# A change to a kernel

A Trainium2 kernel in Tile. Each change is traced through the code before it is run; then its result is given, and at the end why.

## The inputs

From the reference program:

~~~python
D_MODEL = 1024
BATCH = 1
SEQ = 256
DEPTH = 2
RET_HEADS = 4
RET_DK = 64
RET_DV = 128
RET_CHUNK = 128
ROPE_BASE = 10000.0
POOL_GROUPS = 4
POOL_DIM = 128
POOL_WINDOWS = (2, 4, 8, 16)
GDN_HEADS = 4
GDN_DK = 128
GDN_DV = 128
GDN_CONV = 4
GDN_CHUNK = 64
BRANCH_W = 512
N_BRANCH = 3
MOE_GROUPS = 4
MOE_EXPERTS_PER_GROUP = 4
MOE_TOP_K = 2
MOE_HIDDEN = 512
N_EXPERTS = MOE_GROUPS * MOE_EXPERTS_PER_GROUP
DEEPNORM_ALPHA = (2 * DEPTH) ** 0.25
DEEPNORM_BETA = (8 * DEPTH) ** -0.25
LN_EPS = 1e-5
RMS_EPS = 1e-6
IN_SIZES = (RET_HEADS * RET_DK, RET_HEADS * RET_DK, RET_HEADS * RET_DV, RET_HEADS * RET_DV,
            POOL_GROUPS * POOL_DIM,
            GDN_HEADS * GDN_DK, GDN_HEADS * GDN_DK, GDN_HEADS * GDN_DV, GDN_HEADS * GDN_DV,
            GDN_HEADS, GDN_HEADS,
            N_BRANCH * D_MODEL)
IN_COLS = sum(IN_SIZES)
kernel_name = "hybrid_retention_pool_gdn_hiermoe_deepnorm"
~~~

The reference program's inputs, by name, type and shape:

~~~text
x: float32 [1, 256, 1024]
w_in: float32 [2, 1024, 7176]
pool_w: float32 [2, 4, 128, 128]
pool_scale: float32 [2, 512]
conv_w: float32 [2, 4, 1536]
A_log: float32 [2, 4]
dt_bias: float32 [2, 4]
gdn_norm_w: float32 [2, 128]
w_branch: float32 [2, 3, 512, 1024]
w_out: float32 [2, 1024, 1024]
ln1_g: float32 [2, 1024]
ln1_b: float32 [2, 1024]
router_coarse_w: float32 [2, 1024, 4]
router_coarse_b: float32 [2, 4]
router_fine_w: float32 [2, 1024, 16]
router_fine_b: float32 [2, 16]
w_gate: float32 [2, 16, 1024, 512]
w_up: float32 [2, 16, 1024, 512]
w_down: float32 [2, 16, 512, 1024]
ln2_g: float32 [2, 1024]
ln2_b: float32 [2, 1024]
~~~

## The kernel

This version passes the check below. Parts that the changes do not touch are left out, as marked.

~~~python
import math
from contextlib import ExitStack
import numpy as np
import concourse.bass as bass
import concourse.tile as tile
from concourse import mybir
from concourse._compat import with_exitstack
F32 = mybir.dt.float32
F32R = mybir.dt.float32r
I32 = mybir.dt.int32
BF16 = mybir.dt.bfloat16
AF = mybir.ActivationFunctionType
ALU = mybir.AluOpType
AX = mybir.AxisListType
ET = mybir.EngineType
PSUM = bass.MemoryType.PSUM
P = 128
T = 256
D = 1024
DEPTH = 2
ALPHA = (2 * DEPTH) ** 0.25
LN_EPS = 1e-5
RMS_EPS = 1e-6
WINDOWS = (2, 4, 8, 16)
SLOTS = 32
NE = 16
BIG = 1e30
COL = {"rqk": 0, "rv": 512, "rg": 1024, "pu": 1536, "gq": 2048, "gk": 2560, "gv": 3072, "gz": 3584,
       "ba": 4096, "gate": 4104}
GROUPS = (0, 2, 1, 3)
CONST = {}
CONST_W = 0
# ... lines 33 to 36 left out
FIRST_W = CONST["tri"][0]
# ... lines 38 to 47 left out
    def put(name, a):
        o, w = CONST[name]
        c[:, o:o + w] = np.asarray(a, np.float64).reshape(P, w)
# ... lines 51 to 64 left out
        cnt = np.minimum(t + 1, w)
# ... lines 66 to 84 left out
def trunk(ctx: ExitStack, tc: tile.TileContext, x, w_in, pool_w, pool_scale, conv_w, A_log, dt_bias, gdn_norm_w,
# ... lines 86 to 89 left out
    cpool = ctx.enter_context(tc.tile_pool(name="cpool", bufs=1))
    pool = ctx.enter_context(tc.tile_pool(name="pool", bufs=1))
    pa = ctx.enter_context(tc.tile_pool(name="pa", bufs=4, space=PSUM))
    pt = ctx.enter_context(tc.tile_pool(name="pt", bufs=3, space=PSUM))
    pg_ = ctx.enter_context(tc.tile_pool(name="pg", bufs=1, space=PSUM))
    uid = [0]
    def mk(shape, tag, dt=F32, bufs=1, pool_=None):
        uid[0] += 1
        return (pool_ or pool).tile(shape, dt, tag=tag, name=f"{tag}_{uid[0]}", bufs=bufs)
    def ps_a():
        return mk([P, 512], "a", bufs=4, pool_=pa)
    turn = [0]
    def ps_t():
        turn[0] += 1
        if turn[0] > 0 and turn[0] % 4 == 0:
            return mk([P, 512], "g", bufs=1, pool_=pg_)
        return mk([P, 512], "t", bufs=3, pool_=pt)
    def ps4():
        return ps_t().rearrange("p (h i) -> p h i", h=4)
    def ps2():
        return ps_t().rearrange("p (h i) -> p h i", h=2)
    def page(tag, dt=F32, bufs=1, n=1024):
        return mk([P, n], tag, dt, bufs)
    def h4(t):
        return t.rearrange("p (h i) -> p h i", h=4)
    def bh4(t):
        return t.rearrange("p (b h i) -> p b h i", b=2, h=4)
    def dump(name, ap):
        if name in dbg:
            nc.gpsimd.dma_start(dbg[name], ap)
    def small(tag, shape, dt=F32, bufs=1):
        return mk(shape, "s_" + tag, dt, bufs)
    xt = cpool.tile([P, 2, D], F32, name="xt")
    cst = cpool.tile([P, DENSE_0], F32, name="cst")
# ... lines 124 to 127 left out
    R = [mk([P, 2048], f"R{i}") for i in range(5)]
    Mb = [mk([P, 2048], f"M{i}") for i in range(10)]
    T16 = mk([P, 2048], "T16")
    toks = [T16[:, 0:1024], T16[:, 1024:2048]]
    whs, wls = [], []
    def nxt(slots):
        slots.append(slots.pop(0))
        return slots[-1]
    def slots(dt):
        return [mk([P, 2048], n, dt) for n in ("X1", "X2", "W0", "W1")]
    def C(name):
        o, w = CONST[name]
        if o < DENSE_0:
            return cst[:, o:o + w]
        if o < DENSE_1:
            return Mb[8][:, o - DENSE_0:o - DENSE_0 + w]
        return Mb[9][:, o - DENSE_1:o - DENSE_1 + w]
    ident, lt, maskd, tri, ones = C("ident"), C("lt"), C("maskd"), C("tri"), C("ones")
    sel8, selr, sel4 = C("sel8"), C("selr"), C("sel4")
    mlev = C("mlev").rearrange("p (l i) -> p l i", l=6)
    iota = C("iota")
# ... lines 149 to 153 left out
    chan = cpool.tile([P, 104], F32, name="chan")
    trib = cpool.tile([P, P], BF16, name="trib")
    onesb = cpool.tile([P, P], BF16, name="onesb")
    def load_prep():
        nc.sync.dma_start(cst[:, FIRST_W:], consts[:, FIRST_W:DENSE_0])
        prep = page("zs", bufs=2, n=512)
        nc.sync.dma_start(prep[0:96, 0:P], conv_w.rearrange("l i (c p) -> (l i c) p", p=P))
        nc.sync.dma_start(prep[96:104, 0:P], pool_scale.rearrange("l (g p) -> (l g) p", p=P))
        pch = ps_t()
        nc.vector.tensor_copy(trib, tri)
        nc.vector.tensor_copy(onesb, ones)
        nc.tensor.transpose(pch[:, 0:104], prep[0:104, 0:P], ident[0:104, 0:104])
        nc.vector.tensor_copy(chan, pch[:, 0:104])
    ring = list(R)
    def unit(src, cond=None):
        r = ring.pop(0)
        ring.append(r)
        view = r.rearrange("p (a b) -> p a b", a=src.shape[1])
        if cond is None:
            nc.sync.dma_start(view, src)
        else:
            nc.sync.dma_start(view, src, cond=cond)
        return view
    def rows(ap2):
        return ap2.rearrange("(p k) c -> p k c", p=P)
    def kp(ap2):
        return ap2.rearrange("(k p) c -> p k c", p=P)
    last_pow = [None]
    def rstd_of(src_var, n, eps, tag):
        ve = small(tag + "v", [P, n])
        nc.vector.tensor_scalar_add(ve, src_var, eps)
        r = small(tag, [P, n])
        last_pow[0] = nc.gpsimd.tensor_tensor(r, ve, C("mhalf")[:, 0:n], op=ALU.pow)
        return r
    def layer_norm(b, halves, g_bc, b_bc):
        st = small("lnst", [P, 2, 6], bufs=2)
        mv = small("lnmv", [P, 2], bufs=2)
        for c in range(2):
            nc.vector.bn_stats(st[:, c, :], halves[c])
        nc.vector.bn_aggr(mv, st)
        r = rstd_of(mv[:, 1:2], 1, LN_EPS, "lnr")
        on_dve = (0, 1) if b else (0,)
        if b == 0:
            nmr = small("nmr", [P, 1])
            nc.gpsimd.tensor_scalar(nmr, r, mv[:, 0:1], -1.0, op0=ALU.mult, op1=ALU.mult)
        for c in on_dve:
            s = slice(512 * c, 512 * c + 512)
            nc.vector.scalar_tensor_tensor(xt[:, b, s], halves[c], mv[:, 0:1], g_bc[:, s], op0=ALU.subtract, op1=ALU.mult)
        for c in on_dve:
            s = slice(512 * c, 512 * c + 512)
            nc.vector.scalar_tensor_tensor(xt[:, b, s], xt[:, b, s], r, b_bc[:, s], op0=ALU.mult, op1=ALU.add)
        if b == 0:
            s = slice(512, 1024)
            nc.scalar.activation(xt[:, b, s], halves[1], AF.Identity, bias=nmr, scale=r)
            nc.gpsimd.tensor_mul(xt[:, b, s], xt[:, b, s], g_bc[:, s])
            nc.gpsimd.tensor_add(xt[:, b, s], xt[:, b, s], b_bc[:, s])
    def bcast(t, src, n):
        nc.gpsimd.dma_start(t[:, 0:n], src.to_broadcast([P, n]))
        return t[:, 0:n]
    def transpose_rows(src, b, evac):
        s = src.rearrange("p (c k) -> p k c", k=8)
        for q in range(2):
            p = ps4()
            for j in range(4):
                nc.tensor.transpose(p[:, j, :], s[:, 4 * q + j, :], ident)
            evac(p, slice(4 * q, 4 * q + 4), slice(b * P, (b + 1) * P))
    def split_evac(hi, lo):
        def f(p, ks, ts_):
            nc.scalar.copy(hi[:, ks, ts_], p)
            nc.vector.tensor_sub(lo[:, ks, ts_], p, hi[:, ks, ts_])
        return f
    def split_w(src, n=None):
        wh = nxt(whs)
        wl = nxt(wls)
        h, lo = (wh, wl) if n is None else (w.rearrange("p (k n) -> p k n", n=n) for w in (wh, wl))
        nc.scalar.copy(h, src)
        nc.vector.tensor_sub(lo, src, h)
        return wh, wl
    def mm3(acc, hi, lo, wh, wl, first, last):
        nc.tensor.matmul(acc, hi, wh, start=first, stop=False)
        nc.tensor.matmul(acc, lo, wh, start=False, stop=False)
        nc.tensor.matmul(acc, hi, wl, start=False, stop=last)
    def mh(t):
        return t[:, None, :].to_broadcast([P, 4, P])
    def flat(v):
        return v.rearrange("p a b -> p (a b)")
    tbs = [slice(0, P), slice(P, T)]
    for l in range(DEPTH):
        X1, X2, W0, W1 = slots(F32R)
# ... lines 243 to 247 left out
        def proj(c0):
            acc = [ps_a(), ps_a()]
            for hf in range(2):
                u = unit(rows(w_in[l])[:, 4 * hf:4 * hf + 4, c0:c0 + 512])
                for q in range(2):
                    wh, wl = split_w(flat(u[:, 2 * q:2 * q + 2, :]))
                    for kk in range(2):
                        k = 4 * hf + 2 * q + kk
                        s = slice(kk * 512, kk * 512 + 512)
                        for b in range(2):
                            mm3(acc[b], xh[:, k, tbs[b]], xl[:, k, tbs[b]], wh[:, s], wl[:, s], k == 0, k == 7)
            return acc
# ... lines 260 to 277 left out
                    def w(i):
                        c = l * 48 + i * 12 + ci * 4 + h
                        return chan[:, c:c + 1]
# ... lines 281 to 286 left out
        K = gdn_conv("gk", 1, h4(Mb[0][:, 0:1024]))
        Q = gdn_conv("gq", 0, h4(Mb[0][:, 1024:2048]))
        V = gdn_conv("gv", 2, h4(Mb[5][:, 0:1024]))
        def sm(tag, shape=None):
            return small(tag, shape or [P, 2, 4])
        wba = sm("wsm", [P, 8, 32])
# ... lines 293 to 308 left out
        def bc2(t):
            return t[:, None, :].to_broadcast([P, 2, 4])
# ... lines 311 to 330 left out
        for s, src in ((0, K), (1, Q)):
# ... lines 332 to 340 left out
        for hh in range(2):
# ... lines 342 to 351 left out
        brk, rqs = sm("brk"), sm("rqs")
        nc.vector.tensor_mul(brk, beta, rr[:, 0])
        nc.vector.tensor_scalar_mul(rqs, rr[:, 1], P ** -0.5)
        U, E = bh4(Mb[1][:, 0:1024]), bh4(Mb[1][:, 1024:2048])
# ... lines 356 to 436 left out
        WT = bh4(Mb[0][:, 0:1024])
        UU = U
# ... lines 439 to 448 left out
        GO = bh4(Mb[5][:, 0:1024])
# ... lines 450 to 490 left out
        def new_y():
            return mk([P, 4, T], "yh", F32R), mk([P, 4, T], "yl", F32R)
        def lift(r, yh, yl):
            first = mixed[0] is None
            if first:
# ... lines 496 to 503 left out
            for half in range(2):
# ... lines 505 to 511 left out
                for b in range(2):
                    if first:
                        nc.vector.tensor_tensor(mixed[b][:, s], acc[b][half], gates[b][:, s], op=ALU.mult)
                    else:
                        nc.vector.tensor_tensor(gates[b][:, s], acc[b][half], gates[b][:, s], op=ALU.mult)
                        (nc.gpsimd if r == 0 else nc.vector).tensor_add(mixed[b][:, s], mixed[b][:, s], gates[b][:, s])
        def transpose_y(src, b, yh, yl):
            p = ps4()
            for h in range(4):
                nc.tensor.transpose(p[:, h, :], src[:, h, :], ident)
            nc.scalar.copy(yh[:, :, tbs[b]], p)
            nc.vector.tensor_sub(yl[:, :, tbs[b]], p, yh[:, :, tbs[b]])
        acc = proj(COL["rqk"])
# ... lines 525 to 527 left out
        acc = proj(COL["rv"])
# ... lines 529 to 548 left out
        for hh in range(2):
# ... lines 550 to 570 left out
        acc = proj(COL["rg"])
# ... lines 572 to 580 left out
        acc = proj(COL["pu"])
# ... lines 582 to 587 left out
        yh, yl = new_y()
# ... lines 589 to 608 left out
        yh, yl = new_y()
# ... lines 610 to 612 left out
        acc = proj(COL["gz"])
# ... lines 614 to 621 left out
        yh, yl = new_y()
# ... lines 623 to 632 left out
        acc = [[ps_a(), ps_a()], [ps_a(), ps_a()]]
        for u4 in range(4):
# ... lines 635 to 637 left out
            for kk, b in order:
                k = 2 * u4 + kk
                wh, wl = ws[kk]
                for half in range(2):
                    s = slice(half * 512, half * 512 + 512)
                    mm3(acc[b][half], mxh[:, k, tbs[b]], mxl[:, k, tbs[b]], wh[:, s], wl[:, s], k == 0, k == 7)
        for b in range(2):
            for half in range(2):
                s = slice(half * 512, half * 512 + 512)
                nc.vector.scalar_tensor_tensor(xt[:, b, s], xt[:, b, s], ALPHA, acc[b][half], op0=ALU.mult, op1=ALU.add)
            layer_norm(b, [xt[:, b, 0:512], xt[:, b, 512:1024]], lng, lnb)
        dump(f"x1_{l}", xt)
        wr = small("wsm", [P, 8, 32])
        nc.vector.memset(wr, 0.0)
        nc.gpsimd.dma_start(wr[:, :, 0:4], rows(rc_w[l]))
        nc.gpsimd.dma_start(wr[:, :, 4:20], rows(rf_w[l]))
        rbn, rb = small("rbn", [P, 20]), small("rb", [P, 20])
        nc.gpsimd.dma_start(rbn[:, 0:4], rc_b[l:l + 1, :].to_broadcast([P, 4]))
        nc.gpsimd.dma_start(rbn[:, 4:20], rf_b[l:l + 1, :].to_broadcast([P, 16]))
        for at, g in enumerate(GROUPS):
            nc.gpsimd.tensor_copy(rb[:, at:at + 1], rbn[:, g:g + 1])
            nc.gpsimd.tensor_copy(rb[:, 4 + 4 * at:8 + 4 * at], rbn[:, 4 + 4 * g:8 + 4 * g])
        X1, X2, W0, W1 = slots(F32)
        xT = X1.rearrange("p (k t) -> p k t", k=8)
        def ev32(p, ks, ts_):
            nc.scalar.copy(xT[:, ks, ts_], p)
        for b in range(2):
            transpose_rows(xt[:, b, :], b, ev32)
        p = ps_t()
        for i in range(2):
            for j in range(4):
                k = 4 * i + j
                nc.tensor.matmul(p[32 * j:32 * j + 32, 0:T], wr[:, k, :], xT[:, k, :],
                                 start=i == 0, stop=i == 1, tile_position=(0, 32 * j))
        part = page("zs", bufs=2, n=512)
        nc.vector.tensor_copy(part[:, 0:T], p[:, 0:T])
        plg = ps_t()[:, 0:40].rearrange("p (b c) -> p b c", b=2)
        for b in range(2):
            routed = nc.tensor.matmul(plg[:, b, :], part[:, tbs[b]], selr, start=True, stop=True)
        lg = small("lg", [P, 2, 20])
        nc.vector.tensor_tensor(lg, plg, rb[:, None, :].to_broadcast([P, 2, 20]), op=ALU.add)
        acc = [[ps_a(), ps_a()], [ps_a(), ps_a()]]
        aid = small("row", [P, P])
        nc.gpsimd.tensor_scalar_mul(aid, ident, ALPHA)
        def start_acc(b, after):
            with tc.issue_after(after.ins):
                for half in range(2):
                    nc.tensor.matmul(acc[b][half], aid, xt[:, b, half * 512:half * 512 + 512], start=True, stop=False)
        start_acc(0, routed)
        def b4(t):
            return t[:, :, None].to_broadcast([P, 2, 4])
        lg5 = lg.rearrange("p b (g e) -> p (b g) e", g=5)
        other = lg5[:, :, None, :].to_broadcast([P, 10, 4, 4])
        own = lg5[:, :, :, None].to_broadcast([P, 10, 4, 4])
        ge, gt = (page("ul", bufs=2, n=160).rearrange("p (b x) -> p b x", b=2) for _ in range(2))
        beat = small("beat", [P, 2, 5, 4])
        nc.vector.tensor_tensor(ge.rearrange("p b (g e o) -> p (b g) e o", g=5, e=4), other, own, op=ALU.is_ge)
        nc.vector.tensor_tensor(gt.rearrange("p b (g e o) -> p (b g) e o", g=5, e=4), other, own, op=ALU.is_gt)
        nc.vector.tensor_tensor(ge, ge, C("before")[:, None, :].to_broadcast([P, 2, 80]), op=ALU.mult)
        nc.vector.tensor_tensor(ge, ge, gt, op=ALU.max)
        nc.vector.tensor_reduce(beat.rearrange("p b g e -> p (b g e)"),
# ... lines 699 to 702 left out
        og = ohg[:, :, :, None].to_broadcast([P, 2, 4, 4])
        sel = small("sel", [P, 2, 4, 4], BF16)
        for b in range(2):
            nc.vector.scalar_tensor_tensor(sel[:, b].rearrange("p e g -> p g e"), fine[:, b], 1.5, og[:, b],
                                           op0=ALU.is_lt, op1=ALU.mult)
        sel = sel.rearrange("p b e g -> p (b e g)")
        pp = ps_t()[:, 0:48]
        nc.tensor.matmul(pp[:, 0:32], trib, sel, start=True, stop=False)
        nc.tensor.matmul(pp[:, 16:32], onesb, sel[:, 0:16], start=False, stop=True)
        nc.tensor.matmul(pp[:, 32:48], onesb, sel[:, 0:16], start=True, stop=False)
        counted = nc.tensor.matmul(pp[:, 32:48], onesb, sel[:, 16:32], start=False, stop=True)
        pos = small("pos", [P, 2, 16])
        nc.vector.scalar_tensor_tensor(pos.rearrange("p b e -> p (b e)"), pp[:, 0:32], 1.0, sel, op0=ALU.add, op1=ALU.mult)
        G2 = page("t2", bufs=2, n=512).rearrange("p (i b e s) -> p i b e s", i=2, b=2, e=4)
        gT2 = mk([P, 2, T], "t2", F32R, 2)
        def quad_slots(q):
            G = G2[:, q % 2]
            for b in range(2):
                nc.vector.tensor_tensor(G[:, b], pos[:, b, 4 * q:4 * q + 4, None].to_broadcast([P, 4, SLOTS]),
                                        iota[:, None, 0:SLOTS].to_broadcast([P, 4, SLOTS]), op=ALU.is_equal)
            return [G[:, b].rearrange("p e s -> p (e s)") for b in range(2)]
        xks = [xt[:, b, :].rearrange("p (c k) -> p k c", k=8) for b in range(2)]
        xgs = [X1[:, 1024 * i:1024 * i + 1024].rearrange("p (k s) -> p k s", k=8) for i in range(2)]
        def gather(dst, picks, ks, turns):
            p = ps_t()
            width = dst.shape[2]
            view = p[:, 0:len(ks) * width].rearrange("p (k s) -> p k s", s=width)
            for i, k in enumerate(ks):
                for b in range(2):
                    done = nc.tensor.matmul(view[:, i, :], xks[b][:, k, :], picks[b], start=b == 0, stop=b == 1)
            if turns % 2:
                nc.vector.tensor_copy(dst[:, ks[0]:ks[-1] + 1, :], view)
            else:
                nc.scalar.copy(dst[:, ks[0]:ks[-1] + 1, :], view)
            return done
        Gq = quad_slots(0)
        cnt = small("cnt", [P, 16], I32)
        nc.vector.tensor_copy(cnt, pp[:, 32:48])
        for i in range(4):
            done = gather(xgs[0], Gq, [2 * i, 2 * i + 1], i)
        start_acc(1, done)
        scratch = page("zs", bufs=2, n=512)[:, 0:128]
        oh1, oh2, dif = (scratch[:, 32 * i:32 * i + 32].rearrange("p (b g e) -> p b g e", b=2, g=4)
                         for i in range(3))
        mx, ce, pg = small("mx", [P, 2]), small("ce", [P, 2, 4]), small("pg", [P, 2])
        e2, w1 = small("e2", [P, 2]), small("w1", [P, 2])
        for b in range(2):
            nc.vector.scalar_tensor_tensor(oh1[:, b], fine[:, b], 0.0, og[:, b], op0=ALU.is_equal, op1=ALU.mult)
            nc.vector.scalar_tensor_tensor(oh2[:, b], fine[:, b], 1.0, og[:, b], op0=ALU.is_equal, op1=ALU.mult)
        nc.vector.tensor_reduce(mx, lg[:, :, 0:4], axis=AX.X, op=ALU.max)
        nc.vector.tensor_sub(dif, oh2, oh1)
        nc.vector.tensor_sub(ce, lg[:, :, 0:4], b4(mx))
        nc.vector.tensor_mul(dif, dif, lg[:, :, 4:20].rearrange("p b (g e) -> p b g e", g=4))
        nc.scalar.activation(ce, ce, AF.Exp)
        nc.vector.tensor_reduce(e2, dif.rearrange("p b g e -> p b (g e)"), axis=AX.X, op=ALU.add)
        nc.vector.tensor_reduce(pg, ce, axis=AX.X, op=ALU.add)
        nc.scalar.activation(e2, e2, AF.Exp)
        nc.vector.reciprocal(pg, pg)
        nc.vector.tensor_scalar_add(w1, e2, 1.0)
        nc.vector.reciprocal(w1, w1)
        nc.vector.tensor_mul(w1, w1, pg)
        nc.vector.tensor_mul(e2, e2, w1)
        comb = small("comb", [P, 2, 4, 4])
        for b in range(2):
            nc.vector.tensor_scalar_mul(oh1[:, b], oh1[:, b], w1[:, b:b + 1])
        for b in range(2):
            nc.vector.scalar_tensor_tensor(comb[:, b].rearrange("p e g -> p g e"), oh2[:, b], e2[:, b:b + 1], oh1[:, b],
                                           op0=ALU.mult, op1=ALU.add)
        comb = comb.rearrange("p b e g -> p b (e g)")
        dump(f"comb{l}", comb)
        spv = nc.values_load_multi_w_load_instructions(cnt[0:1, :], engines=[ET.SP], min_val=0, max_val=T)[1]
        dense_ring = list(ring)
        ring[:] = [Mb[i] for i in (0, 1, 2, 3, 4, 8, 7, 9, 6, 5)] + ring + [W0, W1, X2, T16]
        held = len(ring)
        units = []
        def expert_unit(i):
            e, j = divmod(i, 6)
            we_ = GROUPS[e % 4] * 4 + e // 4
            if j < 4:
                src = rows((w_up if j % 2 else w_gate)[l, we_])[:, 4 * (j // 2):4 * (j // 2) + 4, :]
            else:
                src = kp(w_down[l, we_])[:, 2 * (j - 4):2 * (j - 4) + 2, :]
            units.append(unit(src, spv[e] > 0 if i >= held else None))
        def fetch(upto):
            while len(units) < min(upto, 6 * NE):
                expert_unit(len(units))
        hhs = [page("ul", bufs=2, n=512) for _ in range(2)]
        y = page("mix0")
        for t in hhs:
            nc.gpsimd.memset(t, 0.0)
        nc.gpsimd.memset(y, 0.0)
        gu = mk([P, 512], "g", bufs=1, pool_=pg_)
        turn[0] = -100000
        def weigh(hi, lo, src, w):
            nc.scalar.activation(hi, src, AF.Identity, scale=w)
            nc.vector.scalar_tensor_tensor(lo, src, w, hi, op0=ALU.mult, op1=ALU.subtract)
        def picks(e, base, rep, n):
            gg = small("wsm", [P, 2, rep, n])
            for b in range(2):
                nc.vector.tensor_scalar(gg[:, b], iota[:, None, 0:n].to_broadcast([P, rep, n]), float(base),
                                        pos[:, b, e:e + 1], op0=ALU.add, op1=ALU.is_equal)
            return [gg[:, b, 0, :] for b in range(2)], [gg[:, b].rearrange("p r s -> p (r s)") for b in range(2)]
        def slot_turn(e, gg, goT):
            wo = small("wo", [P, 1])
            p = ps_t()
            for b in range(2):
                nc.tensor.transpose(p[:, tbs[b]], gg[b], ident)
            for b in range(2):
                nc.tensor.matmul(p[:, T:T + 1], gg[b], comb[:, b, e:e + 1], start=b == 0, stop=b == 1)
            nc.vector.tensor_copy(goT, p[:, 0:T])
            nc.vector.tensor_copy(wo, p[:, T:T + 1])
            return wo
        def overflow_64(e, base):
            u = units[6 * e:6 * e + 6]
            gg, twice = picks(e, base, 2, 64)
            buf = page("yh", n=768)
            xo = buf[:, 0:512].rearrange("p (k s) -> p k s", k=8)
            hoT = buf[:, 512:768].rearrange("p (k s) -> p k s", k=4)
            goT = mk([P, 512], "zs", F32R, 2)[:, 0:T]
            for i in range(2):
                gather(xo, gg, list(range(4 * i, 4 * i + 4)), i)
            p = ps_t()
            for k in range(8):
                for j in range(2):
                    nc.tensor.matmul(p[64 * j:64 * j + 64, :], xo[:, k, :], u[j + 2 * (k // 4)][:, k % 4, :],
                                     start=k == 0, stop=k == 7, tile_position=(0, 64 * j))
            ho = page("yl", n=512)
            nc.scalar.activation(ho[64:128, :], p[0:64, :], AF.Silu)
            nc.vector.tensor_mul(ho[64:128, :], ho[64:128, :], p[64:128, :])
            wo = slot_turn(e, twice, goT)
            p = ps_t()
            for k in range(4):
                nc.tensor.transpose(p[:, 64 * k:64 * k + 64], ho[64:128, k * P:(k + 1) * P], ident[64:128, 64:128])
            nc.scalar.copy(hoT, p[:, 0:T].rearrange("p (k s) -> p k s", k=4))
            p = ps_t()
            for k in range(4):
                for j in range(2):
                    nc.tensor.matmul(p[64 * j:64 * j + 64, :], hoT[:, k, :], u[4 + k // 2][:, k % 2, 512 * j:512 * j + 512],
                                     start=k == 0, stop=k == 3, tile_position=(0, 64 * j))
            yo = mk([P, 2, 512], "mix1", F32R)
            weigh(yo[:, 0, :], yo[:, 1, :], p, wo)
            for i in range(2):
                for b in range(2):
                    for j in range(2):
                        r = slice(64 * j, 64 * j + 64)
                        nc.tensor.matmul(acc[b][j], goT[r, tbs[b]], yo[r, i, :], start=False, stop=False)
        def overflow_128(e, base):
            u = units[6 * e:6 * e + 6]
            gg, once = picks(e, base, 1, P)
            xo = page("yh").rearrange("p (k s) -> p k s", k=8)
            for i in range(2):
                gather(xo, gg, list(range(4 * i, 4 * i + 4)), i)
            pr = ps_t(), ps_t()
            for j, p in enumerate(pr):
                for k in range(8):
                    nc.tensor.matmul(p, xo[:, k, :], u[j + 2 * (k // 4)][:, k % 4, :], start=k == 0, stop=k == 7)
            ho = page("yl", n=512)
            nc.scalar.activation(ho, pr[0], AF.Silu)
            nc.vector.tensor_mul(ho, ho, pr[1])
            goT = mk([P, 512], "zs", F32R, 2)[:, 0:T]
            wo = slot_turn(e, once, goT)
            p = ps4()
            for k in range(4):
                nc.tensor.transpose(p[:, k, :], ho[:, k * P:(k + 1) * P], ident)
            hoT = h4(page("zs", bufs=2, n=512))
            nc.scalar.copy(hoT, p)
            hi, lo = mk([P, D], "mix1", F32R), mk([P, D], "yl", F32R)
            for half in range(2):
                s = slice(half * 512, half * 512 + 512)
                p = ps_t()
                for k in range(4):
                    nc.tensor.matmul(p, hoT[:, k, :], u[4 + k // 2][:, k % 2, s], start=k == 0, stop=k == 3)
                weigh(hi[:, s], lo[:, s], p, wo)
                for yy in (hi, lo):
                    for b in range(2):
                        nc.tensor.matmul(acc[b][half], goT[:, tbs[b]], yy[:, s], start=False, stop=False)
        def gate_up(e):
            xg = xgs[e // 4 % 2]
            es = slice(e % 4 * SLOTS, (e % 4 + 1) * SLOTS)
            p, hh = gu, hhs[e % 2]
            for k in range(8):
                for j in range(4):
                    c = (j % 2) * 256
                    nc.tensor.matmul(p[32 * j:32 * j + 32, 0:256], xg[:, k, es],
                                     units[6 * e + j // 2 + 2 * (k // 4)][:, k % 4, c:c + 256], start=k == 0, stop=k == 7,
                                     tile_position=(0, 32 * j))
            nc.scalar.activation(hh[64:128, 0:256], p[0:64, 0:256], AF.Silu)
            nc.vector.tensor_mul(hh[64:128, 256:512], hh[64:128, 0:256], p[64:128, 0:256])
        def turned(e):
            hh = hhs[e % 2]
            p = ps_t()[:, 0:128].rearrange("p (c s) -> p c s", c=2)
            for c in range(2):
                nc.tensor.transpose(p[:, c, :], hh[64:128, 256 + c * P:256 + (c + 1) * P], ident[64:128, 64:128])
            hT = small("hT", [P, 2, 2, SLOTS])
            nc.vector.tensor_copy(hT, p.rearrange("p c (f s) -> p f c s", f=2))
            return hT
        def down(e, hT):
            p = ps_t()
            for k in range(4):
                for j in range(4):
                    nc.tensor.matmul(p[32 * j:32 * j + 32, 0:256], hT[:, k // 2, k % 2, :],
                                     units[6 * e + 4 + k // 2][:, k % 2, 256 * j:256 * j + 256], start=k == 0, stop=k == 3,
                                     tile_position=(0, 32 * j))
            ys = slice(32 * (e % 4), 32 * (e % 4) + 32)
            for j in range(4):
                dst, src = y[ys, 256 * j:256 * j + 256], p[32 * j:32 * j + 32, 0:256]
                if j % 2:
                    nc.vector.tensor_copy(dst, src)
                else:
                    nc.scalar.copy(dst, src)
        def slot_rows(G, q):
            p = ps_t()
            for b in range(2):
                nc.tensor.transpose(p[:, tbs[b]], G[b], ident)
            for b in range(2):
                nc.tensor.matmul(p[:, T:T + 4], G[b], comb[:, b, 4 * q:4 * q + 4], start=b == 0, stop=b == 1)
            gT = gT2[:, q % 2]
            nc.scalar.copy(gT, p[:, 0:T])
            wq, w4 = small(("mx", "pg")[q % 2], [P, 1]), small("ce", [P, 4])
            nc.vector.tensor_tensor(w4, p[:, T:T + 4], C("quad"), op=ALU.mult)
            nc.vector.tensor_reduce(wq, w4, axis=AX.X, op=ALU.add)
            return gT, wq
        def scatter(gT, wq, last=False):
            hi, lo = mk([P, D], "mix1", F32R), mk([P, D], "yl", F32R)
            for half in range(2):
                s = slice(half * 512, half * 512 + 512)
                weigh(hi[:, s], lo[:, s], y[:, s], wq)
                for i, yy in enumerate((hi, lo)):
                    for b in range(2):
                        nc.tensor.matmul(acc[b][half], gT[:, tbs[b]], yy[:, s], start=False, stop=last and i == 1)
        fetch(held)
        ahead = small("brk", [P, 1])
        nc.scalar.activation(ahead, comb[:, 0, 0:1], AF.Silu)
        ns = {}
        rowsq = {}
        Gs = {0: Gq}
        for e in range(NE):
            q = e // 4
            ns[e] = nc.values_load(cnt[0:1, e:e + 1], engines=[ET.PE, ET.DVE, ET.Activation], min_val=0, max_val=T,
                                   skip_runtime_bounds_check_because="a count of tokens, at most T")
            with tc.If(ns[e] > 0):
                with tc.If(ns[e] > SLOTS) as more:
                    with tc.If(ns[e] > SLOTS + 64) as most:
                        overflow_128(e, SLOTS)
                        gate_up(e)
                    with most.Else():
                        overflow_64(e, SLOTS)
                        gate_up(e)
                    with tc.If(ns[e] > SLOTS + P):
                        overflow_64(e, SLOTS + P)
                        with tc.If(ns[e] > SLOTS + P + 64):
                            overflow_64(e, SLOTS + P + 64)
                with more.Else():
                    gate_up(e)
            if e:
                hT = turned(e - 1)
            if e % 4 == 1 and q < 3:
                Gs[q + 1] = quad_slots(q + 1)
            if q < 3:
                ks = ([], [0, 1], [2, 3, 4], [5, 6, 7])[e % 4]
                if ks:
                    gather(xgs[(q + 1) % 2], Gs[q + 1], ks, e)
            if e % 4 == 2:
                rowsq[q] = slot_rows(Gs[q], q)
            if e % 4 == 1 and q:
                scatter(*rowsq[q - 1])
            if e:
                with tc.If(ns[e - 1] > 0):
                    down(e - 1, hT)
            fetch(6 * e + 4 + held)
        hT = turned(NE - 1)
        with tc.If(ns[NE - 1] > 0):
            down(NE - 1, hT)
        scatter(*rowsq[3], True)
        turn[0] = 0
        gb = ring[0]
        ring[:] = [r for r in ring if any(r is x_ for x_ in R)]
        lng, lnb = gb[:, 0:1024], gb[:, 1024:2048]
        nc.sync.dma_start(lng, ln2_g[l:l + 1, :].to_broadcast([P, D]))
        nc.sync.dma_start(lnb, ln2_b[l:l + 1, :].to_broadcast([P, D]))
        for b in range(2):
            layer_norm(b, acc[b], lng, lnb)
# ... lines 985 to 987 left out
_INS = ["x", "w_in", "pool_w", "pool_scale", "conv_w", "A_log", "dt_bias", "gdn_norm_w", "w_branch", "w_out",
        "ln1_g", "ln1_b", "router_coarse_w", "router_coarse_b", "router_fine_w", "router_fine_b",
        "w_gate", "w_up", "w_down", "ln2_g", "ln2_b"]
_OUTS = [((1, T, D), "float32")]
def kernel(**inputs):
# ... lines 993 to 997 left out
    for name in _INS + ["consts"]:
        a = np.ascontiguousarray(inputs[name])
        arrays[f"in_{name}_dram"] = a
        args.append(nc.dram_tensor(f"in_{name}_dram", a.shape, mybir.dt.from_np(a.dtype), kind="ExternalInput").ap())
    for i, (shape, dtype) in enumerate(_OUTS):
        dt = mybir.dt.from_np(np.dtype(dtype))
        args.append(nc.dram_tensor(f"out_{i}_dram", shape, dt, kind="ExternalOutput").ap())
# ... lines 1005 to 1009 left out
~~~

## The check

Each version is built for the chip and then run in the instruction-level simulator with its race detector on. The run must end, and the outputs must be finite and agree with the reference within bounds. A version can fail by a data race, a semaphore race, a deadlock, NaN or inf, wrong values, a read of memory that it has not written, or a refusal by the build. The simulator fills memory that was never written with NaN and refuses most reads of bytes that still belong to an earlier tile. Tile gives a tile its slot at its first write; tiles of one tag take their slots in the order in which the code first writes them, while other ready work may be reordered; a deadlock over slots is found when the kernel is built. The race detector takes semaphore waits and drains, with what follows from them, as order. Queue order serves between TensorE's matmuls and transposes, except in the row-tile case below; on another engine it does not order a compute instruction's write after an earlier compute instruction's read, whatever the distance. It also counts as data races, when nothing orders them, two engines on one PSUM bank and 32-partition quadrant, reads included; two matmuls from different row tiles of one tiling mode into one bank and quadrant; and two Pool instructions in which different Q7 cores both read or both write the same 16 partitions, the cores being counted from each operand's start partition. A wait on an engine's compute instruction covers its earlier compute instructions. Most reads of SBUF or PSUM bytes last written under another tensor's name are refused, padding included.

## Change 1, to the kernel above

~~~diff
--- before.py
+++ after.py
@@ -165,15 +165,21 @@
         nc.tensor.transpose(pch[:, 0:104], prep[0:104, 0:P], ident[0:104, 0:104])
         nc.vector.tensor_copy(chan, pch[:, 0:104])
     ring = list(R)
-    def unit(src, cond=None):
+    def pieces(src, cond=None):
         r = ring.pop(0)
         ring.append(r)
-        view = r.rearrange("p (a b) -> p a b", a=src.shape[1])
-        if cond is None:
-            nc.sync.dma_start(view, src)
-        else:
-            nc.sync.dma_start(view, src, cond=cond)
-        return view
+        views, at = [], 0
+        for piece in r if type(r) is tuple else (r,):
+            k = piece.shape[1] * src.shape[1] // 2048
+            views.append(piece.rearrange("p (a b) -> p a b", a=k))
+            if cond is None:
+                nc.sync.dma_start(views[-1], src[:, at:at + k, :])
+            else:
+                nc.sync.dma_start(views[-1], src[:, at:at + k, :], cond=cond)
+            at += k
+        return views
+    def unit(src):
+        return pieces(src)[0]
     def rows(ap2):
         return ap2.rearrange("(p k) c -> p k c", p=P)
     def kp(ap2):
@@ -647,6 +653,13 @@
                 nc.vector.scalar_tensor_tensor(xt[:, b, s], xt[:, b, s], ALPHA, acc[b][half], op0=ALU.mult, op1=ALU.add)
             layer_norm(b, [xt[:, b, 0:512], xt[:, b, 512:1024]], lng, lnb)
         dump(f"x1_{l}", xt)
+        acc = [[ps_a(), ps_a()], [ps_a(), ps_a()]]
+        aid = small("row", [P, P])
+        nc.gpsimd.tensor_scalar_mul(aid, ident, ALPHA)
+        def start_acc(b, half, after=None):
+            with tc.issue_after(after.ins) if after else ExitStack():
+                nc.tensor.matmul(acc[b][half], aid, xt[:, b, half * 512:half * 512 + 512], start=True, stop=False)
+        start_acc(0, 0)
         wr = small("wsm", [P, 8, 32])
         nc.vector.memset(wr, 0.0)
         nc.gpsimd.dma_start(wr[:, :, 0:4], rows(rc_w[l]))
@@ -676,14 +689,7 @@
             routed = nc.tensor.matmul(plg[:, b, :], part[:, tbs[b]], selr, start=True, stop=True)
         lg = small("lg", [P, 2, 20])
         nc.vector.tensor_tensor(lg, plg, rb[:, None, :].to_broadcast([P, 2, 20]), op=ALU.add)
-        acc = [[ps_a(), ps_a()], [ps_a(), ps_a()]]
-        aid = small("row", [P, P])
-        nc.gpsimd.tensor_scalar_mul(aid, ident, ALPHA)
-        def start_acc(b, after):
-            with tc.issue_after(after.ins):
-                for half in range(2):
-                    nc.tensor.matmul(acc[b][half], aid, xt[:, b, half * 512:half * 512 + 512], start=True, stop=False)
-        start_acc(0, routed)
+        start_acc(0, 1, routed)
         def b4(t):
             return t[:, :, None].to_broadcast([P, 2, 4])
         lg5 = lg.rearrange("p b (g e) -> p (b g) e", g=5)
@@ -711,6 +717,7 @@
         nc.tensor.matmul(pp[:, 16:32], onesb, sel[:, 0:16], start=False, stop=True)
         nc.tensor.matmul(pp[:, 32:48], onesb, sel[:, 0:16], start=True, stop=False)
         counted = nc.tensor.matmul(pp[:, 32:48], onesb, sel[:, 16:32], start=False, stop=True)
+        start_acc(1, 0, counted)
         pos = small("pos", [P, 2, 16])
         nc.vector.scalar_tensor_tensor(pos.rearrange("p b e -> p (b e)"), pp[:, 0:32], 1.0, sel, op0=ALU.add, op1=ALU.mult)
         G2 = page("t2", bufs=2, n=512).rearrange("p (i b e s) -> p i b e s", i=2, b=2, e=4)
@@ -723,7 +730,8 @@
             return [G[:, b].rearrange("p e s -> p (e s)") for b in range(2)]
         xks = [xt[:, b, :].rearrange("p (c k) -> p k c", k=8) for b in range(2)]
         xgs = [X1[:, 1024 * i:1024 * i + 1024].rearrange("p (k s) -> p k s", k=8) for i in range(2)]
-        def gather(dst, picks, ks, turns):
+        def gather(dst, picks, ks, turns, at=None):
+            at = ks[0] if at is None else at
             p = ps_t()
             width = dst.shape[2]
             view = p[:, 0:len(ks) * width].rearrange("p (k s) -> p k s", s=width)
@@ -731,16 +739,16 @@
                 for b in range(2):
                     done = nc.tensor.matmul(view[:, i, :], xks[b][:, k, :], picks[b], start=b == 0, stop=b == 1)
             if turns % 2:
-                nc.vector.tensor_copy(dst[:, ks[0]:ks[-1] + 1, :], view)
+                nc.vector.tensor_copy(dst[:, at:at + len(ks), :], view)
             else:
-                nc.scalar.copy(dst[:, ks[0]:ks[-1] + 1, :], view)
+                nc.scalar.copy(dst[:, at:at + len(ks), :], view)
             return done
         Gq = quad_slots(0)
         cnt = small("cnt", [P, 16], I32)
         nc.vector.tensor_copy(cnt, pp[:, 32:48])
         for i in range(4):
             done = gather(xgs[0], Gq, [2 * i, 2 * i + 1], i)
-        start_acc(1, done)
+        start_acc(1, 1, done)
         scratch = page("zs", bufs=2, n=512)[:, 0:128]
         oh1, oh2, dif = (scratch[:, 32 * i:32 * i + 32].rearrange("p (b g e) -> p b g e", b=2, g=4)
                          for i in range(3))
@@ -757,6 +765,8 @@
         nc.vector.tensor_reduce(e2, dif.rearrange("p b g e -> p b (g e)"), axis=AX.X, op=ALU.add)
         nc.vector.tensor_reduce(pg, ce, axis=AX.X, op=ALU.add)
         nc.scalar.activation(e2, e2, AF.Exp)
+        ahead = small("brk", [P, 2])
+        nc.scalar.activation(ahead, e2, AF.Silu)
         nc.vector.reciprocal(pg, pg)
         nc.vector.tensor_scalar_add(w1, e2, 1.0)
         nc.vector.reciprocal(w1, w1)
@@ -772,7 +782,8 @@
         dump(f"comb{l}", comb)
         spv = nc.values_load_multi_w_load_instructions(cnt[0:1, :], engines=[ET.SP], min_val=0, max_val=T)[1]
         dense_ring = list(ring)
-        ring[:] = [Mb[i] for i in (0, 1, 2, 3, 4, 8, 7, 9, 6, 5)] + ring + [W0, W1, X2, T16]
+        halves = (page("mix0"), mk([P, 1024], "W2"))
+        ring[:] = [Mb[i] for i in (0, 1, 2, 3, 4, 8, 7, 9, 6, 5)] + ring + [halves, W0, W1, X2, T16]
         held = len(ring)
         units = []
         def expert_unit(i):
@@ -782,62 +793,64 @@
                 src = rows((w_up if j % 2 else w_gate)[l, we_])[:, 4 * (j // 2):4 * (j // 2) + 4, :]
             else:
                 src = kp(w_down[l, we_])[:, 2 * (j - 4):2 * (j - 4) + 2, :]
-            units.append(unit(src, spv[e] > 0 if i >= held else None))
+            units.append([v[:, k, :] for v in pieces(src, spv[e] > 0 if i >= held else None) for k in range(v.shape[1])])
         def fetch(upto):
             while len(units) < min(upto, 6 * NE):
                 expert_unit(len(units))
-        hhs = [page("ul", bufs=2, n=512) for _ in range(2)]
-        y = page("mix0")
-        for t in hhs:
-            nc.gpsimd.memset(t, 0.0)
+        hh = page("ul", bufs=2, n=512)
+        y = page("yh")
+        gg = small("wsm", [P, 2, P])
+        nc.gpsimd.memset(hh, 0.0)
         nc.gpsimd.memset(y, 0.0)
         gu = mk([P, 512], "g", bufs=1, pool_=pg_)
         turn[0] = -100000
         def weigh(hi, lo, src, w):
             nc.scalar.activation(hi, src, AF.Identity, scale=w)
             nc.vector.scalar_tensor_tensor(lo, src, w, hi, op0=ALU.mult, op1=ALU.subtract)
-        def picks(e, base, rep, n):
-            gg = small("wsm", [P, 2, rep, n])
+        def picks(e, base):
             for b in range(2):
-                nc.vector.tensor_scalar(gg[:, b], iota[:, None, 0:n].to_broadcast([P, rep, n]), float(base),
-                                        pos[:, b, e:e + 1], op0=ALU.add, op1=ALU.is_equal)
-            return [gg[:, b, 0, :] for b in range(2)], [gg[:, b].rearrange("p r s -> p (r s)") for b in range(2)]
-        def slot_turn(e, gg, goT):
+                nc.vector.tensor_scalar(gg[:, b, :], iota, float(base), pos[:, b, e:e + 1], op0=ALU.add, op1=ALU.is_equal)
+        def slot_turn(e, n):
+            goT = mk([P, 512], "zs", F32R, 2)[:, 0:T]
             wo = small("wo", [P, 1])
             p = ps_t()
-            for b in range(2):
-                nc.tensor.transpose(p[:, tbs[b]], gg[b], ident)
-            for b in range(2):
-                nc.tensor.matmul(p[:, T:T + 1], gg[b], comb[:, b, e:e + 1], start=b == 0, stop=b == 1)
+            for j in range(P // n):
+                out = p[n * j:n * j + n]
+                for b in range(2):
+                    nc.tensor.matmul(out[:, tbs[b]], gg[:, b, 0:n], ident, start=True, stop=True, tile_position=(0, n * j))
+                for b in range(2):
+                    nc.tensor.matmul(out[:, T:T + 1], gg[:, b, 0:n], comb[:, b, e:e + 1], start=b == 0, stop=b == 1,
+                                     tile_position=(0, n * j))
             nc.vector.tensor_copy(goT, p[:, 0:T])
             nc.vector.tensor_copy(wo, p[:, T:T + 1])
-            return wo
-        def overflow_64(e, base):
+            return goT, wo
+        def gathered(n):
+            xo = []
+            for i in range(2):
+                xo.append(page("zs", bufs=2, n=512)[:, 0:4 * n].rearrange("p (k s) -> p k s", k=4))
+                gather(xo[i], [gg[:, b, 0:n] for b in range(2)], list(range(4 * i, 4 * i + 4)), i, 0)
+            return [xo[k // 4][:, k % 4, :] for k in range(8)]
+        def overflow_64(e):
             u = units[6 * e:6 * e + 6]
-            gg, twice = picks(e, base, 2, 64)
-            buf = page("yh", n=768)
-            xo = buf[:, 0:512].rearrange("p (k s) -> p k s", k=8)
-            hoT = buf[:, 512:768].rearrange("p (k s) -> p k s", k=4)
-            goT = mk([P, 512], "zs", F32R, 2)[:, 0:T]
-            for i in range(2):
-                gather(xo, gg, list(range(4 * i, 4 * i + 4)), i)
+            xo = gathered(64)
             p = ps_t()
             for k in range(8):
                 for j in range(2):
-                    nc.tensor.matmul(p[64 * j:64 * j + 64, :], xo[:, k, :], u[j + 2 * (k // 4)][:, k % 4, :],
+                    nc.tensor.matmul(p[64 * j:64 * j + 64, :], xo[k], u[j + 2 * (k // 4)][k % 4],
                                      start=k == 0, stop=k == 7, tile_position=(0, 64 * j))
             ho = page("yl", n=512)
             nc.scalar.activation(ho[64:128, :], p[0:64, :], AF.Silu)
             nc.vector.tensor_mul(ho[64:128, :], ho[64:128, :], p[64:128, :])
-            wo = slot_turn(e, twice, goT)
+            goT, wo = slot_turn(e, 64)
             p = ps_t()
             for k in range(4):
                 nc.tensor.transpose(p[:, 64 * k:64 * k + 64], ho[64:128, k * P:(k + 1) * P], ident[64:128, 64:128])
+            hoT = page("ul", bufs=2, n=512)[:, 0:T].rearrange("p (k s) -> p k s", k=4)
             nc.scalar.copy(hoT, p[:, 0:T].rearrange("p (k s) -> p k s", k=4))
             p = ps_t()
             for k in range(4):
                 for j in range(2):
-                    nc.tensor.matmul(p[64 * j:64 * j + 64, :], hoT[:, k, :], u[4 + k // 2][:, k % 2, 512 * j:512 * j + 512],
+                    nc.tensor.matmul(p[64 * j:64 * j + 64, :], hoT[:, k, :], u[4 + k // 2][k % 2][:, 512 * j:512 * j + 512],
                                      start=k == 0, stop=k == 3, tile_position=(0, 64 * j))
             yo = mk([P, 2, 512], "mix1", F32R)
             weigh(yo[:, 0, :], yo[:, 1, :], p, wo)
@@ -846,32 +859,28 @@
                     for j in range(2):
                         r = slice(64 * j, 64 * j + 64)
                         nc.tensor.matmul(acc[b][j], goT[r, tbs[b]], yo[r, i, :], start=False, stop=False)
-        def overflow_128(e, base):
+        def overflow_128(e):
             u = units[6 * e:6 * e + 6]
-            gg, once = picks(e, base, 1, P)
-            xo = page("yh").rearrange("p (k s) -> p k s", k=8)
-            for i in range(2):
-                gather(xo, gg, list(range(4 * i, 4 * i + 4)), i)
+            xo = gathered(P)
             pr = ps_t(), ps_t()
             for j, p in enumerate(pr):
                 for k in range(8):
-                    nc.tensor.matmul(p, xo[:, k, :], u[j + 2 * (k // 4)][:, k % 4, :], start=k == 0, stop=k == 7)
+                    nc.tensor.matmul(p, xo[k], u[j + 2 * (k // 4)][k % 4], start=k == 0, stop=k == 7)
             ho = page("yl", n=512)
             nc.scalar.activation(ho, pr[0], AF.Silu)
             nc.vector.tensor_mul(ho, ho, pr[1])
-            goT = mk([P, 512], "zs", F32R, 2)[:, 0:T]
-            wo = slot_turn(e, once, goT)
+            goT, wo = slot_turn(e, P)
             p = ps4()
             for k in range(4):
                 nc.tensor.transpose(p[:, k, :], ho[:, k * P:(k + 1) * P], ident)
-            hoT = h4(page("zs", bufs=2, n=512))
+            hoT = h4(page("ul", bufs=2, n=512))
             nc.scalar.copy(hoT, p)
             hi, lo = mk([P, D], "mix1", F32R), mk([P, D], "yl", F32R)
             for half in range(2):
                 s = slice(half * 512, half * 512 + 512)
                 p = ps_t()
                 for k in range(4):
-                    nc.tensor.matmul(p, hoT[:, k, :], u[4 + k // 2][:, k % 2, s], start=k == 0, stop=k == 3)
+                    nc.tensor.matmul(p, hoT[:, k, :], u[4 + k // 2][k % 2][:, s], start=k == 0, stop=k == 3)
                 weigh(hi[:, s], lo[:, s], p, wo)
                 for yy in (hi, lo):
                     for b in range(2):
@@ -879,17 +888,16 @@
         def gate_up(e):
             xg = xgs[e // 4 % 2]
             es = slice(e % 4 * SLOTS, (e % 4 + 1) * SLOTS)
-            p, hh = gu, hhs[e % 2]
+            p = gu
             for k in range(8):
                 for j in range(4):
                     c = (j % 2) * 256
                     nc.tensor.matmul(p[32 * j:32 * j + 32, 0:256], xg[:, k, es],
-                                     units[6 * e + j // 2 + 2 * (k // 4)][:, k % 4, c:c + 256], start=k == 0, stop=k == 7,
+                                     units[6 * e + j // 2 + 2 * (k // 4)][k % 4][:, c:c + 256], start=k == 0, stop=k == 7,
                                      tile_position=(0, 32 * j))
             nc.scalar.activation(hh[64:128, 0:256], p[0:64, 0:256], AF.Silu)
             nc.vector.tensor_mul(hh[64:128, 256:512], hh[64:128, 0:256], p[64:128, 0:256])
         def turned(e):
-            hh = hhs[e % 2]
             p = ps_t()[:, 0:128].rearrange("p (c s) -> p c s", c=2)
             for c in range(2):
                 nc.tensor.transpose(p[:, c, :], hh[64:128, 256 + c * P:256 + (c + 1) * P], ident[64:128, 64:128])
@@ -901,7 +909,7 @@
             for k in range(4):
                 for j in range(4):
                     nc.tensor.matmul(p[32 * j:32 * j + 32, 0:256], hT[:, k // 2, k % 2, :],
-                                     units[6 * e + 4 + k // 2][:, k % 2, 256 * j:256 * j + 256], start=k == 0, stop=k == 3,
+                                     units[6 * e + 4 + k // 2][k % 2][:, 256 * j:256 * j + 256], start=k == 0, stop=k == 3,
                                      tile_position=(0, 32 * j))
             ys = slice(32 * (e % 4), 32 * (e % 4) + 32)
             for j in range(4):
@@ -931,48 +939,48 @@
                     for b in range(2):
                         nc.tensor.matmul(acc[b][half], gT[:, tbs[b]], yy[:, s], start=False, stop=last and i == 1)
         fetch(held)
-        ahead = small("brk", [P, 1])
-        nc.scalar.activation(ahead, comb[:, 0, 0:1], AF.Silu)
-        ns = {}
         rowsq = {}
         Gs = {0: Gq}
+        picks(0, SLOTS)
         for e in range(NE):
             q = e // 4
-            ns[e] = nc.values_load(cnt[0:1, e:e + 1], engines=[ET.PE, ET.DVE, ET.Activation], min_val=0, max_val=T,
-                                   skip_runtime_bounds_check_because="a count of tokens, at most T")
-            with tc.If(ns[e] > 0):
-                with tc.If(ns[e] > SLOTS) as more:
-                    with tc.If(ns[e] > SLOTS + 64) as most:
-                        overflow_128(e, SLOTS)
+            n = nc.values_load(cnt[0:1, e:e + 1], engines=[ET.PE, ET.DVE, ET.Activation], min_val=0, max_val=T,
+                               skip_runtime_bounds_check_because="a count of tokens, at most T")
+            with tc.If(n > 0):
+                with tc.If(n > SLOTS) as more:
+                    with tc.If(n > SLOTS + 64) as most:
+                        overflow_128(e)
                         gate_up(e)
                     with most.Else():
-                        overflow_64(e, SLOTS)
+                        overflow_64(e)
                         gate_up(e)
-                    with tc.If(ns[e] > SLOTS + P):
-                        overflow_64(e, SLOTS + P)
-                        with tc.If(ns[e] > SLOTS + P + 64):
-                            overflow_64(e, SLOTS + P + 64)
+                    with tc.If(n > SLOTS + P):
+                        picks(e, SLOTS + P)
+                        overflow_64(e)
+                        with tc.If(n > SLOTS + P + 64):
+                            picks(e, SLOTS + P + 64)
+                            overflow_64(e)
                 with more.Else():
                     gate_up(e)
-            if e:
-                hT = turned(e - 1)
-            if e % 4 == 1 and q < 3:
-                Gs[q + 1] = quad_slots(q + 1)
+            fetch(6 * e + 4 + held)
+            if e + 1 < NE:
+                picks(e + 1, SLOTS)
             if q < 3:
-                ks = ([], [0, 1], [2, 3, 4], [5, 6, 7])[e % 4]
-                if ks:
-                    gather(xgs[(q + 1) % 2], Gs[q + 1], ks, e)
-            if e % 4 == 2:
+                if e % 4 == 0:
+                    Gs[q + 1] = quad_slots(q + 1)
+                gather(xgs[(q + 1) % 2], Gs[q + 1], [2 * (e % 4)], e)
+            elif e % 4 == 0:
                 rowsq[q] = slot_rows(Gs[q], q)
-            if e % 4 == 1 and q:
+            hT = turned(e)
+            if q < 3:
+                gather(xgs[(q + 1) % 2], Gs[q + 1], [2 * (e % 4) + 1], e + 1)
+            if e % 4 == 2 and q < 3:
+                rowsq[q] = slot_rows(Gs[q], q)
+            if e % 4 == 0 and q:
                 scatter(*rowsq[q - 1])
-            if e:
-                with tc.If(ns[e - 1] > 0):
-                    down(e - 1, hT)
-            fetch(6 * e + 4 + held)
-        hT = turned(NE - 1)
-        with tc.If(ns[NE - 1] > 0):
-            down(NE - 1, hT)
+            with tc.If(n > 0):
+                down(e, hT)
+            fetch(6 * e + 6 + held)
         scatter(*rowsq[3], True)
         turn[0] = 0
         gb = ring[0]
~~~

### Trace

1. Hunks in order.
 - `unit` becomes `pieces` plus a thin `unit`. A ring entry may be a tuple of tiles, with one DMA per piece.
 - `acc`, `aid` and `start_acc` move ahead of the router. `start_acc` takes one half at a time, touching tags "a" and "row".
 - `start_acc(0, 1, routed)`, `(1, 0, counted)` and `(1, 1, done)` are placed later.
 - `gather` gains `at`.
 - `ahead` moves up and reads `e2` (tag "s_brk").
 - The ring gains `halves` (tag "mix0" plus the 4 KiB tag "W2"), and units become lists of rows.
 - There is one `hh` (tag "ul"), `y` moves to "yh", and `gg` is one long-lived "s_wsm" tile.
 - `picks`, `slot_turn`, `gathered` and both overflows are rewritten; `hoT` moves to "ul".
 - The expert loop runs `turned(e)` and `down(e)` in their own trip, with two fetches per trip.

2. `pieces` shapes. For an R tile of 2048 columns, `k = 2048 * a // 2048 = a`, so the view equals the old one and `unit` returns it whole. For `halves`, a gate source [P,4,512] gives k = 2 twice, over source blocks 0:2 and 2:4. A down source [P,2,1024] gives k = 1 twice. The comprehension yields 4 rows of 512 or 2 rows of 1024, and the readers index `[k % 4][:, c:c + 256]` and `[k % 2][:, 256 * j:...]`. Bounds hold.

3. Ring arithmetic. The length is 10 + 5 + 5 = 20, so `held` is 20 and `halves` sits at index 15. It takes units 15, 35, 55, 75 and 95. Could `gb = ring[0]` be the tuple, which has no column slicing? After 96 pops the head is 96 mod 20 = 16, which is `W0`, a [P,2048] F32 tile. The filter by `r is x_` then drops the tuple and keeps R in its order. W0's last unit is 76 (e = 12, j = 4), read by `down(12)` before the gamma load in the code.

4. Does a fetch overwrite a unit before its reader is traced? Unit i replaces unit i - 20. At e = 0 the first fetch reaches unit 23 and replaces 0 to 3, after `gate_up(0)`, and after the overflows, which also read units 4 and 5. The second reaches 25 and replaces 4 and 5, after `down(0)`. At e = 7 the limits are units 65 and 67, replacing up to 45 and 47, which are expert 7's last gate/up and last down unit. At e = 15 the 96 cap makes both empty. Each write follows its readers in the code, so Tile puts the waits. A DMA skipped by `cond` leaves bytes that only `tc.If(n > 0)` blocks read.

5. Early `start_acc(0, 0)`. It writes a bank of tag "a" whose old tile is read by the `ALPHA, acc[b][half]` instructions; those precede it in the code, so the slot comes free. First writes go (0,0), (0,1), (1,0), (1,1), the creation order. No printed `ps_a()` lies between. It reads `xt[:, 0, 0:512]` after `layer_norm(0, ...)`, and `aid` after its Pool multiply. Each bank gets `start=True` once before the accumulating matmuls. With `after=None`, `ExitStack()` is an imported context.

6. `ahead` reads `e2` between the Exp and `tensor_mul(e2, e2, w1)`. The multiply is a tracked write after read. Values are exp(second - first), at most 1, so Silu is finite. Shape [P,2] fits the tag's earlier [P,2,4].

7. "ul" has two slots. `hh` holds one for the whole expert phase while `hoT` comes and goes. Does a second `hoT` wait on `hh` for ever? The allocator takes a slot from the free pool, so the second `hoT` takes the slot that the first left. `ge` and `gt` are last read before `sel`, so `hh` gets a slot.

8. "zs" has two slots. `gathered` takes both for `xo[0]` and `xo[1]`, whose last reads are the gate/up matmuls. `goT` is first written after `slot_turn`'s matmuls, later on TensorE than those reads. No read of `xo` follows, so no cycle. In the next overflow the second `xo` may wait for `goT`, whose last reader is the earlier `acc` matmul. `scratch` is dead once `comb` is written.

9. `gathered` passes `at` 0 for both halves. `gather` then writes `dst[:, 0:4, :]`, all of a [P,4,n] view, with 4 * 128 = 512 PSUM columns at most. The parameter name `picks` only shadows inside `gather`. Every column read later is written.

10. `slot_turn` computes `gg.T @ ident` in place of a transpose. For n = 64 it writes partitions 0:64 and 64:128 at `tile_position` (0,0) and (0,64): column tiles with K = 128, hence one row tile. The Trainium skill's PSUM page lets column tiles share a bank on disjoint partitions. Do the repeated `start=True` flags spoil a sum? They clear bits per bank and written quadrant, not data, and the only accumulating pair, column T, is last in its own quadrants. For n = 128 one pass fills 128 partitions. All of `p[:, 0:T + 1]` is written before the DVE copies.

11. `gg` life. `picks(0, SLOTS)` fills [P,2,128] before trip 0. `picks(e + 1, SLOTS)` comes after every overflow of e. The extra `picks` for 160 and 224 run on DVE inside their If blocks, where DVE holds `n`. `iota` is now used whole. The passing code slices `0:n` up to 128, so it has at least 128 columns; its exact width is set in left-out lines. An `iota` wider than 128 would be a shape mismatch; that stays a small open risk.

12. `hh` across trips. `gate_up(e)` writes partitions 64:128 and `turned(e)` reads them in the same trip. With n = 0, `turned` reads the zero fill or the previous expert's values under the same name, and `down` is skipped. One buffer costs only a wait.

13. `y` and the quads. At e = 4, `scatter(*rowsq[0])` precedes `down(4)`, which is the first to replace row block 0:32. The same holds at 8 and 12. `rowsq[3]` is made at e = 12 before quad 2 is scattered: `gT2[:, 1]` and tag "pg" against `gT2[:, 0]` and "mx", so no clash. `G2[:, 1]` of quad 1 is read at e = 6 and replaced at e = 8. Rows of a skipped expert are finite and get zero weight through `wq`. The last `scatter(..., True)` follows `down(15)`.

14. Quad gathers. Trips 0 to 3 write k = 0 and 1, 2 and 3, 4 and 5, 6 and 7 into the other half of X1. Quad q + 1 therefore starts with all eight blocks, and the half being written has no reader in quad q.

15. Tags. "yh" holds 4 KiB for `y`, as for [P,4,T]; the overflows no longer use it. "mix0" holds 4 KiB either way, written wholly by DMA before any read. "W2" holds 4 KiB. Printed tiles already come to roughly 200 KiB besides `cst`, against about 208 usable; the total cannot be formed because the `cst` width and several tags are left out. Splitting the new ring entry into two pieces of 4 KiB fits a budget that was counted.

16. Weighing. No fault follows from the printed lines. Riskiest is the long-lived `hh` beside the rotating `hoT` in "ul", closed by allocation from free slots; next is the gamma load, closed by 96 mod 20 = 16. What remains is SBUF space and the width of `iota`, both build refusals. The forecast is that the version passes.

Verdict before the run: it passes the check (chance of passing: 79 in 100).

### Result

The version deadlocked.

~~~text
DeadlockException: Deadlock detected!
Tile ul_323_2829 (needed by I-2766, BassTileConditionalBlock from kernel.py::957) is waiting for a slot of tag 'ul' of pool 'pool' (bufs=2); only 1 of that tag's slots is held (by ul_280_2496), but this control-flow block can't start until as many are free as its body uses.
If the tiles on a line above must be live at the same time, raise bufs= for their tag or give some of them another tag.
  line 1013, in kernel: with tile.TileContext(nc) as tc:
~~~

## Trying a fix

Tag "ul" has two slots, and `ul_280_2496`, the only one held, is likely `hh`, live for the whole expert phase. Counted from the hunk header, line 957 is `with tc.If(n > SLOTS + P):`. Its body calls `overflow_64` twice, and each call makes a `hoT` in "ul"; `ul_323_2829` is likely one of them. The block needs as many free slots as its body uses, here evidently two, while `hh` leaves one. Step 7 assumed reuse of one slot tile by tile. The change set this off by moving both overflows' `hoT` into "ul". The repair can take them from a tag without a long-lived tile. "zs" serves: its two `xo` tiles are dead before `goT` and `hoT` are needed, and no new bytes arise. `overflow_128` has the same slip.

~~~diff
--- before.py
+++ after.py
@@ -846,5 +846,5 @@
             for k in range(4):
                 nc.tensor.transpose(p[:, 64 * k:64 * k + 64], ho[64:128, k * P:(k + 1) * P], ident[64:128, 64:128])
-            hoT = page("ul", bufs=2, n=512)[:, 0:T].rearrange("p (k s) -> p k s", k=4)
+            hoT = page("zs", bufs=2, n=512)[:, 0:T].rearrange("p (k s) -> p k s", k=4)
             nc.scalar.copy(hoT, p[:, 0:T].rearrange("p (k s) -> p k s", k=4))
             p = ps_t()
@@ -874,5 +874,5 @@
             for k in range(4):
                 nc.tensor.transpose(p[:, k, :], ho[:, k * P:(k + 1) * P], ident)
-            hoT = h4(page("ul", bufs=2, n=512))
+            hoT = h4(page("zs", bufs=2, n=512))
             nc.scalar.copy(hoT, p)
             hi, lo = mk([P, D], "mix1", F32R), mk([P, D], "yl", F32R)
~~~

No conditional body asks for "ul" any more, so `hh` can keep its slot. In "zs" the order is `xo[0]`, `xo[1]`, `goT`, `hoT`, at most two live at once, and `scratch` is dead before the loop, so both slots can be free at each block's start. Space is unchanged. The risk is a second fault hidden behind the deadlock: SBUF space, the width of `iota`, or a race. Chance of passing: 80 in 100.

The patched version passed the check.

The run confirms that the overflows' `hoT` tiles in "ul" were the fault, and that the space and the width of `iota` hold. The patch cures the fault, though it was not run on a chip. It gives up some freedom: each overflow now rotates four tiles through the two "zs" slots instead of three. The try's sentence that `overflow_128` has the same slip is not borne out: it draws one `hoT` in "ul", and the message does not name the If at line 951, which calls it. The message names only the block at line 957, whose body draws two through `overflow_64`. Both hunks were patched in the same run, so neither is proven alone.

## Why change 1 failed

The deciding rule is the message's own: the block "can't start until as many are free as its body uses". An If block is scheduled as one unit, so the slots that its body takes have to be free before it starts. The tile kept outside, `hh`, is still used after the block, so it cannot give its slot back before the block starts.

The need grows with the body's tiles, but never past the tag's slots. The passing version draws eight "zs" tiles in the body at line 957, over two slots, because nothing outside holds either of them.

In the kernel before the change both `hhs` tiles held "ul", but no overflow drew a tile of that tag; `hoT` lay in "yh" or "zs".

On a chip. The build stops while the instructions are being ordered, so no program exists and nothing reaches a chip.

The trace in hindsight. Step 7 raised the right question, then closed it with "the second `hoT` takes the slot that the first left". Reuse inside the body does not settle what the block asks for before it starts. The count to make was over the whole body at line 957, nested block included: two `hoT` tiles beside a held `hh`, in a tag of two. Step 16 repeats the error with "closed by allocation from free slots".

Step 8 reasoned the same way about "zs". Its result stands because nothing outside keeps a "zs" slot through the block, since `scratch` is dead by then. The patched version adds `hoT` to that tag and passes.

The risks left open in steps 11 and 15, the width of `iota` and the space for "W2", did not come true. The recounted ring and fetch numbers of steps 3 and 4 hold.

To carry over. When a tile is made to live across Tile `If` blocks, look for tiles of its tag in each whole block body, nested branches included. A body that draws several and does not use the held tile, like the one at line 957, may take every slot of the tag, and those slots must be free at the block's start. Do not count on reuse inside the body to make room beside a tile held outside.
